# A change to a kernel

A Trainium2 kernel in raw Bass. Each change is traced through the code before it is run; then its result is given, and at the end why.

## The inputs

From the reference program:

~~~python
D_MODEL = 1024
BATCH = 1
SEQ = 1024
DEPTH = 2
ROPE_THETA = 10000.0
NORM_EPS = 1e-6
Q_BLOCK = 128
DIFF_HEADS = 4
DIFF_HEAD_DIM = 64
DIFF_QK_WIDTH = DIFF_HEADS * 2 * DIFF_HEAD_DIM
DIFF_WIDTH = DIFF_HEADS * 2 * DIFF_HEAD_DIM
DIFF_SUBLN_EPS = 1e-5
MLA_HEADS = 4
MLA_NOPE_DIM = 64
MLA_ROPE_DIM = 32
MLA_V_DIM = 64
MLA_Q_RANK = 256
MLA_KV_RANK = 128
MLA_WIDTH = MLA_HEADS * MLA_V_DIM
RET_HEADS = 4
RET_QK_DIM = 64
RET_V_DIM = 64
RET_CHUNK = 128
RET_QK_WIDTH = RET_HEADS * RET_QK_DIM
RET_WIDTH = RET_HEADS * RET_V_DIM
RET_GN_EPS = 1e-6
MIX_WIDTH = DIFF_WIDTH + MLA_WIDTH + RET_WIDTH
IN_SIZES = (DIFF_QK_WIDTH, DIFF_QK_WIDTH, DIFF_WIDTH,
            MLA_Q_RANK, MLA_KV_RANK, MLA_ROPE_DIM,
            RET_QK_WIDTH, RET_QK_WIDTH, RET_WIDTH, RET_WIDTH)
IN_COLS = sum(IN_SIZES)
FFN_HIDDEN = -(-8 * D_MODEL // (3 * 256)) * 256
kernel_name = "hybrid_diff_mla_retention_block"
_drawn_inputs = setup_inputs
def setup_inputs(seed: int = 0) -> dict:
    key = jax.random.key(seed)
    ks = jax.random.split(key, 24)
    f32 = jnp.float32
    L = DEPTH
    def dense(k, shape, fan_in):
        return jax.random.normal(k, shape, f32) * (fan_in ** -0.5)
    def gain(k, shape):
        return 1.0 + 0.01 * jax.random.normal(k, shape, f32)
    x = jax.random.normal(ks[0], (BATCH, SEQ, D_MODEL), f32)
    positions = (jnp.arange(SEQ, dtype=jnp.int32)[None, :]
                 + jax.random.randint(ks[1], (BATCH, 1), 0, 1024, dtype=jnp.int32))
    return {
        "x": x,
        "positions": positions,
        "attn_norm": gain(ks[2], (L, D_MODEL)),
        "w_in": dense(ks[3], (L, D_MODEL, IN_COLS), D_MODEL),
        "diff_lam_q1": 0.1 * jax.random.normal(ks[4], (L, DIFF_HEAD_DIM), f32),
        "diff_lam_k1": 0.1 * jax.random.normal(ks[5], (L, DIFF_HEAD_DIM), f32),
        "diff_lam_q2": 0.1 * jax.random.normal(ks[6], (L, DIFF_HEAD_DIM), f32),
        "diff_lam_k2": 0.1 * jax.random.normal(ks[7], (L, DIFF_HEAD_DIM), f32),
        "diff_subln": gain(ks[8], (L, 2 * DIFF_HEAD_DIM)),
        "mla_q_norm": gain(ks[9], (L, MLA_Q_RANK)),
        "mla_w_uq": dense(ks[10], (L, MLA_Q_RANK, MLA_HEADS * (MLA_NOPE_DIM + MLA_ROPE_DIM)), MLA_Q_RANK),
        "mla_kv_norm": gain(ks[11], (L, MLA_KV_RANK)),
        "mla_w_ukv": dense(ks[12], (L, MLA_KV_RANK, MLA_HEADS * (MLA_NOPE_DIM + MLA_V_DIM)), MLA_KV_RANK),
        "ret_gn_w": gain(ks[13], (L, RET_WIDTH)),
        "ret_gn_b": 0.01 * jax.random.normal(ks[14], (L, RET_WIDTH), f32),
        "w_out": dense(ks[15], (L, MIX_WIDTH, D_MODEL), MIX_WIDTH),
        "ffn_norm": gain(ks[16], (L, D_MODEL)),
        "w_gate": dense(ks[17], (L, D_MODEL, FFN_HIDDEN), D_MODEL),
        "w_up": dense(ks[18], (L, D_MODEL, FFN_HIDDEN), D_MODEL),
        "w_down": dense(ks[19], (L, FFN_HIDDEN, D_MODEL), FFN_HIDDEN),
        "final_norm": gain(ks[20], (D_MODEL,)),
    }
def setup_inputs(seed=0):
    import zlib
    import numpy as np
    out = dict(_drawn_inputs(seed))
    spreads = {}
    factors = {'attn_norm': 3.706,
     'diff_subln': 7.842,
     'mla_q_norm': 8.0,
     'mla_kv_norm': 8.0,
     'ret_gn_w': 8.0,
     'ret_gn_b': 8.0,
     'ffn_norm': 6.233,
     'final_norm': 5.914}
    for name, (base, spread) in spreads.items():
        noise = np.random.default_rng([zlib.crc32(name.encode()), seed]).standard_normal(out[name].shape)
        drawn = base * np.exp(spread * noise) if base else spread * noise
        out[name] = jnp.asarray(drawn.astype(out[name].dtype))
    for name, factor in factors.items():
        out[name] = (out[name] * factor).astype(out[name].dtype)
    return out
~~~

## The kernel

This version passes the check below. Parts that the changes do not touch are left out, as marked.

~~~python
import math
from contextlib import ExitStack
import numpy as np
import concourse.bass as bass
from concourse import mybir
F32 = mybir.dt.float32
F32R = mybir.dt.float32r
I32 = mybir.dt.int32
ALU = mybir.AluOpType
ACT = mybir.ActivationFunctionType
AX_X = mybir.AxisListType.X
P = 128
DEPTH = 2
SEQ = 1024
D = 1024
T = SEQ // P
KD = D // P
DESC = range(T - 1, -1, -1)
DIFF_HEADS, DIFF_DIM = 4, 64
MLA_HEADS, NOPE, ROPE, MLA_V = 4, 64, 32, 64
# ... lines 21 to 27 left out
KH = KD // 2
DIFF_W = DIFF_HEADS * 2 * DIFF_DIM
# ... lines 30 to 35 left out
MIX_RET = DIFF_W + MLA_HEADS * MLA_V
# ... lines 37 to 41 left out
Z_MLA, Z_RET, Z_UNITS = 4 * T, 5 * T, 7 * T
ROPE_RET = 4 * T
ATT_UNITS = DIFF_HEADS * T + MLA_HEADS * T
def groups_of_four(t):
# ... lines 46 to 52 stand in the diff
    return [u for u in (a + T - 1,) if 0 <= u < DIFF_HEADS * T]
def mla_roped(u):
    return 1 if u < 2 else 2 if u < 6 else 3
def mla_scaled(u):
    return u // 4 + 1
DIFF_STEPS = range(-T, DIFF_HEADS * T + 2)
def diff_rings():
    ring, after = 2 * KD, {}
    for a in DIFF_STEPS:
        if 0 <= a - 1 < DIFF_HEADS * T:
            ring += groups_of_four(T - 1 - (a - 1) % T)
        for u in diff_transposes(a):
# ... lines 65 to 74 stand in the diff
    inv_sum=ATT_UNITS, lam_ratio=DIFF_HEADS * T, p_ready=DIFF_HEADS * T, pv_done=ATT_UNITS, o_free=ATT_UNITS,
    o_sq=DIFF_HEADS * T, o_ms=3 * DIFF_HEADS * T, o_rr=DIFF_HEADS * T, o_out=ATT_UNITS,
    mix_out0=8 * ATT_UNITS, mix_out1=8 * ATT_UNITS,
    m_sq=T, m_sq2=T, m_ms=2, m_rstd=2, m_kab=2, m_krope=3, u_done=T, m_nope=T, m_vhi=T, m_qab=T, u_free=T,
# ... lines 79 to 131 left out
def hybrid_block_kernel(nc, x, positions, attn_norm, w_in, diff_lam_q1, diff_lam_k1, diff_lam_q2, diff_lam_k2,
# ... lines 133 to 141 left out
    KB = 1024
    HT, WSLOT, XREG, EREG, MREG, CREG = 0, 64 * KB, 128 * KB, 160 * KB, 176 * KB, 200 * KB
    def sb(name, shape, dt, at):
        return nc.alloc_sbuf_tensor_at(name, shape, dt, offset=base + at)
# ... lines 146 to 151 left out
    slots = [WSLOT, WSLOT + 32 * KB]
    w_diff = [weight(f"w_diff{i}", [P, KD, 3 * P], slots[i]) for i in range(2)]
    w_mla = weight("w_mla", [P, KD, MLA_COLS], slots[0])
    w_uq = weight("w_uq", [P, Q_RANK // P, MLA_HEADS * MLA_QK], slots[1])
    w_ukv = weight("w_ukv", [P, MLA_HEADS * (NOPE + MLA_V)], slots[1] + 8 * KB)
    w_ret = weight("w_ret", [P, KD, 4 * P], slots[0])
    w_o = [weight(f"w_o{i}", [P, KD, 512], slots[i]) for i in range(2)]
    fw = [{name: weight(f"fw{m}_{name}", [P, KH, P], (slots[0], XREG + 16 * KB)[m] + 4 * KB * i)
           for i, name in enumerate(("a11", "s2", "a12", "s3", "s1", "a22", "s4"))} for m in range(2)]
    fw_a21 = [sb(f"fw_a21_{m}", [P, KH, P], F32, slots[0] + (28 + 2 * m) * KB) for m in range(2)]
    X = sb("X", [P, T, D], F32, XREG)
# ... lines 163 to 169 left out
    mk_hi = sb("mk_hi", [MLA_QK, SEQ], F32R, XREG + 8 * KB)
    mk_lo = sb("mk_lo", [MLA_QK, SEQ], F32R, XREG + 12 * KB)
    m_v = sb("m_v", [P, T, MLA_HEADS, 2, MLA_V], F32R, XREG + 16 * KB)
    pt_hi = sb("pt_hi", [P, T, P], F32R, EREG)
# ... lines 174 to 181 stand in the diff
    d_mx = [sb(f"d_mx{i}", [P, P], F32, MREG + 22 * KB + 512 * i) for i in range(2)]
    d_sum = [sb(f"d_sum{i}", [P, P], F32, MREG + 20 * KB + 512 * i) for i in range(2)]
    m_sum = [sb(f"m_sum{i}", [P, MLA_V], F32, slots[1] + 8 * KB + 256 * i) for i in range(2)]
    square_out = sb("square_out", [P, P], F32, MREG + 17 * KB)
    m_q = sb("m_q", [P, T, MLA_HEADS, MLA_QK], F32, MREG)
    m_k = sb("m_k", [P, T, MLA_HEADS, MLA_QK], F32, MREG + 12 * KB)
    m_z = sb("m_z", [P, T, MLA_COLS], F32, slots[1] + 16 * KB)
    ct_hi = [sb(f"ct_hi{i}", [P, 3, P], F32R, slots[1] + (12, 29)[i] * KB) for i in range(2)]
    ct_lo = [sb(f"ct_lo{i}", [P, 3, P], F32R, slots[1] + (12, 29)[i] * KB + 1536) for i in range(2)]
    mk_a = sb("mk_a", [P, T, 2, 16], F32, EREG + 11 * KB)
    mk_b = sb("mk_b", [P, T, 2, 16], F32, EREG + 15 * KB)
    mq_a = sb("mq_a", [P, MLA_HEADS, 2, 16], F32, EREG + 5120)
    mq_b = sb("mq_b", [P, MLA_HEADS, 2, 16], F32, EREG + 5632)
    m_square = sb("m_square", [P, Q_RANK], F32, MREG + 21 * KB)
    decay = sb("decay", [P, RET_PAIRS, 2 * P], F32, EREG)
    gn_w = sb("gn_w", [P, RET_W], F32, EREG + 2 * KB)
    gn_b = sb("gn_b", [P, RET_W], F32, EREG + 3 * KB)
    rt_hi = [sb(f"rt_hi{i}", [P, 3, P], F32R, HT + 12 * KB + 1536 * i) for i in range(3)]
    rt_lo = [sb(f"rt_lo{i}", [P, 3, P], F32R, HT + 17 * KB + 1536 * i) for i in range(3)]
    rk_hi = [sb(f"rk_hi{i}", [P, P], F32R, EREG + 10 * KB + 512 * i) for i in range(2)]
    rk_lo = [sb(f"rk_lo{i}", [P, P], F32R, EREG + 11 * KB + 512 * i) for i in range(2)]
    rv = [sb(f"rv{i}", [P, 2, 2, RET_DIM], F32R, HT + (22 + i) * KB) for i in range(5)]
    r_z = [sb(f"r_z{n}", [P, 4 * P], F32, slots[1] + (16 + 2 * n) * KB if n < T else
# ... lines 205 to 227 left out
    low, high = slice(0, KH), slice(KH, KD)
# ... lines 229 to 268 left out
    ident = keep("ident", [P, P])
# ... lines 270 to 316 left out
    assert taken[0] <= 184, taken[0]
    assert base + at[0] <= nc.sbuf_usable_end, at[0] - CREG
# ... lines 319 to 321 left out
    with ctx:
        ctx.enter_context(nc.allow_non_contiguous_dma(reason="columns of gains and positions, a few KB"))
        banks = ctx.enter_context(nc.psum_tensor("banks", [P, 8, 512], F32))
        S = {name: ctx.enter_context(nc.semaphore(name)) for name in PER}
# ... lines 326 to 328 left out
        SCORE = [banks[:, 0:2, :].rearrange("p b n -> p (b n)"), banks[:, 2:4, :].rearrange("p b n -> p (b n)")]
        Z_BANK, O_BANK = 4, 7
        def z_bank(u):
            return O_BANK if u < T and u % 2 else Z_BANK
        TR_BANKS = (5, 6)
        NORM_BANKS = (4, 5, 6, 7)
        RET_INNER, RET_STATE, RET_OUT = (0, 1), 7, (2, 3)
        def tokens(t, n=1):
            return slice(t * P, (t + n) * P)
        def tile_of(unit):
            return T - 1 - unit % T
# ... lines 340 to 345 stand in the diff
        ROUND_RET = (0, 17)
        FINAL_POOL = 4
        NORM_TILES = (4, 5, 6, 7, 0, 1, 2, 3)
        def slot(chunk):
# ... lines 350 to 352 left out
        def _(sp):
            sp.dma_start(consts[:], const_dram).then_inc(S["const_in"], 16)
            sp.dma_start(ident[:], const_dram[:, C_IDENT:C_IDENT + P]).then_inc(S["const_in"], 16)
# ... lines 356 to 363 left out
            with sp.Fori(0, DEPTH) as L:
# ... lines 365 to 426 left out
                sp.wait_ge(S["pv_done"], L * PER["pv_done"] + ATT_UNITS)
# ... lines 428 to 435 left out
                sp.sem_inc(S["passed"], 1)
                sp.wait_ge(S["tr_done"], L * PER["tr_done"] + RING - 2 * 2 * KD - RET_UNITS + T + 2)
                load_out(1)
                sp.wait_ge(S["x_saved"], L * PER["x_saved"] + 16)
                sp.sem_inc(S["passed"], 1)
                for half in range(2):
                    sp.wait_ge(S["tr_done"], L * PER["tr_done"] + RING - NORM2_RINGS - 2 * KD + (half + 1) * KD)
# ... lines 443 to 462 left out
                sp.sem_inc(S["passed"], 1)
                sp.wait_ge(S["tr_done"], L * PER["tr_done"] + RING)
# ... lines 465 to 531 left out
        def _(pe):
# ... lines 533 to 535 left out
            def products(bank, pairs, first=True, last=True, resumes=False):
                mm = None
                for i, (lhsT, rhs) in enumerate(pairs):
                    mm = pe.matmul(bank, lhsT, rhs, start=first and i == 0, stop=last and i == len(pairs) - 1,
# ... lines 540 to 543 left out
            with pe.Fori(0, DEPTH) as L:
                ring, freed = [0], [0]
# ... lines 546 to 549 left out
                def take_ring(n_banks=2):
                    r = ring[0]
                    if r - n_banks + 1 > freed[0]:
                        pe.wait_ge(S["tr_free"], L * PER["tr_free"] + r - n_banks + 1)
                    ring[0] += 1
                    return banks[:, (TR_BANKS if n_banks == 2 else NORM_BANKS)[r % n_banks], :]
# ... lines 556 to 562 left out
                def project(u, t, chunk, w, n, parts=(0, 1)):
# ... lines 564 to 571 left out
                    for part in parts:
                        pairs = [pair for k in range(part * KD // 2, (part + 1) * KD // 2) for pair in
                                 split((ht_hi[:, k, tokens(t)], ht_lo[:, k, tokens(t)]), (w[0][:, k, :], w[1][:, k, :]))]
                        mm = products(bank, pairs, first=part == 0, last=part == 1)
# ... lines 576 to 585 left out
                def diff_transpose(u):
# ... lines 587 to 590 left out
                    tr.then_inc(S["tr_done"], 1)
                    assert qk_ring[u] == ring[0]
                def diff_scores(a):
                    t = tile_of(a)
                    if a % T == 0:
                        pe.wait_ge(S["tr_free"], L * PER["tr_free"] + qk_ring[a + T - 1])
                    for m in range(2):
# ... lines 598 to 600 left out
                        for c in range(0, (t + 1) * P, 512):
# ... lines 602 to 604 left out
                            mm = products(SCORE[m][:, c:c + n], [(dq_hi[:, m, tokens(t)], keys), (dq_lo[:, m, tokens(t)], keys)],
                                          last=not diagonal)
                        mm = pe.matmul(SCORE[m][:, tokens(t)], ident_r[:], mask_r[:], start=False, stop=True)
                        mm.then_inc(S["s_done"], 1)
                def weighted(bank, hi, lo, v, width):
                    for kb, v_kb in enumerate(v):
                        pe.matmul(bank[:, 0:2 * width], hi[:, kb, :], v_kb.rearrange("p c d -> p (c d)"), start=kb == 0, stop=False)
                        mm = pe.matmul(bank[:, 0:width], lo[:, kb, :], v_kb[:, 0, :], start=False, stop=kb == len(v) - 1)
                    mm.then_inc(S["pv_done"], 1)
                def transpose_probs(tile, t):
                    for b in range(0, t + 1, 4):
# ... lines 616 to 618 left out
                        tr.then_inc(S["tr_done"], 1)
# ... lines 620 to 625 left out
                def diff_output(a):
# ... lines 627 to 629 left out
                    if a >= 1:
                        pe.wait_ge(S["o_free"], L * PER["o_free"] + a)
                    if p_ring[a] > freed[0]:
                        pe.wait_ge(S["tr_free"], L * PER["tr_free"] + p_ring[a])
# ... lines 634 to 636 left out
                def mla_transpose_latents(u):
# ... lines 638 to 641 left out
                    tr.then_inc(S["tr_done"], 1)
                    ct_ring[u] = ring[0]
                ct_ring = {}
                def mla_up(u):
# ... lines 646 to 650 left out
                    if u == 0:
                        pe.wait_ge(S["s_exp"], L * PER["s_exp"] + 2 * DIFF_HEADS * T)
                    pe.wait_ge(S["tr_free"], L * PER["tr_free"] + ct_ring[u])
# ... lines 654 to 679 left out
                def mla_transpose(u):
# ... lines 681 to 687 left out
                    pe.transpose(bank[0:MLA_QK, P:2 * P], m_k[:, T - 1 - t, h, :], ident[:]).then_inc(S["tr_done"], 1)
                    mqk_ring[u] = ring[0]
                mqk_ring, mp_ring = {}, {}
                def mla_scores(a):
                    t = tile_of(a)
                    j = 2 * DIFF_UNITS + a
                    if a % T == 0:
                        pe.wait_ge(S["tr_free"], L * PER["tr_free"] + mqk_ring[a + T - 1])
# ... lines 696 to 703 left out
                def mla_probs(a):
                    if 0 <= a < MLA_UNITS:
                        pe.wait_ge(S["s_exp"], L * PER["s_exp"] + 2 * DIFF_UNITS + a + 1)
                        transpose_probs(mexpo[a % 2], tile_of(a))
                        mp_ring[a] = ring[0]
                def mla_output(a):
                    if not 0 <= a < MLA_UNITS:
                        return
                    h, t = a // T, tile_of(a)
                    pe.wait_ge(S["o_free"], L * PER["o_free"] + DIFF_UNITS + a)
# ... lines 714 to 720 stand in the diff
                    if u < T + 2:
                        mla_up(u - 2)
                    if u >= 4:
                        mla_transpose(u - 4)
# ... lines 725 to 730 left out
                for a in MLA_STEPS:
                    if a < MLA_UNITS and a % T:
                        mla_scores(a)
                    ret_project(a, 0)
                    mla_probs(a - 1)
                    ret_project(a, 1)
# ... lines 737 to 742 stand in the diff
                    n = p * T + t
                    pe.wait_ge(S["r_xz"], L * PER["r_xz"] + n + 1)
                    bank = take_ring()
                    pe.transpose(bank[:, tokens(0)], r_rot[n][:, 0:2, :].rearrange("p a d -> p (a d)"), ident[:])
                    pe.transpose(bank[:, tokens(1)], r_rot[n][:, 2:4, :].rearrange("p a d -> p (a d)"), ident[:])
                    pe.transpose(bank[:, tokens(2)], r_xzt[n % 3][:, 0:2, :].rearrange("p a d -> p (a d)"), ident[:])\
                        .then_inc(S["tr_done"], 1)
                    ret_ready[n] = ring[0]
                ret_ready = {}
                def ret_inner(p, t):
                    n = p * T + t
                    pe.wait_ge(S["tr_free"], L * PER["tr_free"] + ret_ready[n])
# ... lines 755 to 757 left out
                    for j in range(2):
                        at_ = slice(64 * j, 64 * j + 64)
                        mm = products(banks[:, RET_INNER[j], 0:P], split((hi[at_, 1, :], lo[at_, 1, :]), (hi[at_, 0, :], lo[at_, 0, :])))
                    mm.then_inc(S["ri_done"], 1)
# ... lines 762 to 770 left out
                def ret_output(p, t):
# ... lines 772 to 780 left out
                    for j in range(2):
# ... lines 782 to 785 left out
                        for i, (hi, lo, sides) in enumerate(operands):
                            pe.matmul(banks[:, RET_OUT[j], 0:P].rearrange("p (c d) -> p c d", c=2), hi, sides, start=i == 0, stop=False)
                            mm = pe.matmul(banks[:, RET_OUT[j], 0:64], lo, sides[:, 0, :], start=False, stop=i == len(operands) - 1)
                    mm.then_inc(S["ro_done"], 1)
                pe.wait_ge(S["s_exp"], L * PER["s_exp"] + PER["s_exp"])
                pe.wait_ge(S["o_free"], L * PER["o_free"] + PER["o_free"])
# ... lines 792 to 817 left out
                def transpose_last_tile():
                    pe.wait_ge(S["n_xn"], L * PER["n_xn"] + 2 * T)
                    for c in range(2):
# ... lines 821 to 823 left out
                        tr.then_inc(S["tr_done"], 1)
                    assert ring[0] == RING
                def gate_up(g, has_before):
                    for m in range(2):
                        order = gu_order(not has_before and m == 0)
                        for i, p in enumerate(order):
# ... lines 830 to 851 left out
                            if not has_before and m == 1 and p == 1:
                                pe.wait_ge(S["tr_free"], L * PER["tr_free"] + RING - 1)
# ... lines 854 to 862 left out
                for i in range(DN_STEPS):
# ... lines 864 to 876 left out
                    for j in range(4):
                        mm = products(banks[:, (4 if p in (6, 7, 4) else 0) + j, :],
# ... lines 879 to 882 left out
        def _(act):
# ... lines 884 to 890 left out
            with act.Fori(0, DEPTH) as L:
                ring = [0]
# ... lines 893 to 971 left out
                def diff_exponentials(a):
                    if 0 <= a < DIFF_UNITS:
                        for m in range(2):
                            if a >= 2:
                                act.wait_ge(S["pv_done"], L * PER["pv_done"] + a - 1)
# ... lines 977 to 985 left out
                def mla_high(u):
# ... lines 987 to 989 left out
                    act.activation(ct_hi[u % 2][:].rearrange("p b n -> p (b n)"), banks[:, TR_BANKS[r % 2], 0:3 * P], ACT.Copy).then_inc(S["tr_hi"], 1)
                def mla_up(u):
                    t = tile_of(u)
                    act.wait_ge(S["u_done"], L * PER["u_done"] + u + 1)
                    if u == 5:
                        act.wait_ge(S["mix_out0"], L * PER["mix_out0"] + 16 * DIFF_HEADS * T // 2)
                        act.wait_ge(S["mix_out1"], L * PER["mix_out1"] + 16 * DIFF_HEADS * T // 2)
                    qb = banks[:, 2 * (u % 2), 0:MLA_HEADS * MLA_QK].rearrange("p (h d) -> p h d", h=MLA_HEADS)
                    kvb = banks[:, 2 * (u % 2) + 1, :].rearrange("p (h d) -> p h d", h=MLA_HEADS)
                    act.activation(m_v[:, t, :, 0, :], kvb[:, :, NOPE:], ACT.Copy).then_inc(S["m_vhi"], 1)
# ... lines 1000 to 1028 left out
                def mla_qk(u):
# ... lines 1030 to 1033 left out
                    act.activation(mk_hi[:, tokens(t)], bank[:, P:2 * P], ACT.Copy).then_inc(S["tr_hi"], 1)
# ... lines 1035 to 1050 left out
                def ret_scaled(n):
                    act.wait_ge(S["rope_sum"], L * PER["rope_sum"] + ROPE_RET + n + 1)
                    if n >= 3:
                        act.wait_ge(S["tr_done"], L * PER["tr_done"] + ret_ring + n - 2)
# ... lines 1055 to 1069 left out
                def ret_high(n):
# ... lines 1071 to 1073 left out
                    act.activation(rt_hi[n % 3][:].rearrange("p b n -> p (b n)"), banks[:, TR_BANKS[r % 2], 0:3 * P], ACT.Copy)\
                        .then_inc(S["tr_hi"], 1)
# ... lines 1076 to 1084 left out
                for a in MLA_STEPS:
                    if 0 <= a - 1 < MLA_UNITS:
                        high_probs(DIFF_UNITS + a - 1, tile_of(a - 1), mpt_hi[(a - 1) % 2], 1)
                    if 0 <= a < MLA_UNITS:
                        exponentials(2 * DIFF_UNITS + a, mexpo[a % 2][:, 0:(tile_of(a) + 1) * P], a, 0, tile_of(a))
                    if a in ret_unit_at:
# ... lines 1091 to 1096 stand in the diff
                        if 0 <= a - ROUND_RET[p] < PARTS:
                            weights(CH_RET + p, [a - ROUND_RET[p]])
                    if a > MLA_UNITS:
                        n = a - MLA_UNITS - 1
# ... lines 1101 to 1124 left out
                def evict_rows(dst, blocks, n=512):
                    for k in blocks:
                        r = round_ring()
                        st = act.activation(dst[:, k % KH, 0:n], banks[:, NORM_BANKS[r % 4], 0:n], ACT.Copy, scale=ffn_gain[:, k:k + 1])
                        st.then_inc(S["tr_free"], 1)
# ... lines 1130 to 1132 left out
                for t in range(T):
                    square_rows(1, t, t, "out_add", T + t + 1)
                    if t == T - 3:
                        act.wait_ge(S["x_kept0"], L * PER["x_kept0"] + PER["x_kept0"])
                        evict_rows(f11, range(KH))
                        act.wait_ge(S["tr_free"], L * PER["tr_free"] + RING - NORM2_RINGS + KH)
                        h_high(1, f11[:])
                    if t == T - 2:
                        evict_rows(f21, range(KH, KD))
                        act.wait_ge(S["tr_free"], L * PER["tr_free"] + RING - NORM2_RINGS + 2 * KH)
                        h_high(2, f21[:])
                def evict_last_tile():
# ... lines 1145 to 1153 left out
                    act.wait_ge(S["tr_free"], L * PER["tr_free"] + RING - 1)
# ... lines 1155 to 1234 left out
        def _(dve):
            dve.sem_inc(S["x_done"], X_CREDIT)
            dve.sem_inc(S["db_sum"], SUM_CREDIT)
# ... lines 1238 to 1250 left out
            table_step(dve.tensor_scalar(turns[:], ang[:], 1.0 / (2 * math.pi), magic, ALU.mult, ALU.add))
            table_step(dve.tensor_scalar(turns[:], turns[:], magic, None, ALU.subtract))
            left = 2 * math.pi
            for bits in (5, 13, 30, 50):
                part = round(left * 2.0 ** bits) / 2.0 ** bits
                left -= part
                table_step(dve.scalar_tensor_tensor(red[:], turns[:], -part, ang[:] if bits == 5 else red[:], ALU.mult, ALU.add))
            top = float(np.nextafter(np.float32(math.pi), np.float32(0)))
            table_step(dve.tensor_scalar(red[:], red[:], top, -top, ALU.min, ALU.max))
            table_step(dve.scalar_tensor_tensor(cosarg[:], red[:], -1.0, red[:], ALU.mult, ALU.max))
# ... lines 1261 to 1270 stand in the diff
                        dve.wait_ge(S["n_rstd"], L * PER["n_rstd"] + roots)
                        dve.tensor_scalar(halves[t // 4][:, t % 4, :], X[:, t, :], row_rstd[:, t:t + 1], None, ALU.mult)\
                            .then_inc(S["n_xn"], 1)
                def low_rows(half, gain, blocks=range(KD)):
                    for k in blocks:
# ... lines 1276 to 1279 left out
                        if gain is None:
                            lo = dve.tensor_tensor(ht_lo[:, k, at_], bank, hi, ALU.subtract)
                        else:
                            lo = dve.scalar_tensor_tensor(ht_lo[:, k, at_], bank, gain[:, k:k + 1], hi, ALU.mult, ALU.subtract)
                        lo.then_inc(S["tr_free"], 1)
# ... lines 1285 to 1288 left out
                low_rows(1, attn_gain, range(4, KD))
                low_rows(0, attn_gain)
                for m in range(2):
                    if m:
                        dve.wait_ge(S["lam"], L * PER["lam"] + 1)
                    dve.tensor_tensor_reduce(lam_prod[:], lam_vec[:, 2 * m, :], lam_vec[:, 2 * m + 1, :], 1.0, 0.0, ALU.mult,
                                             ALU.add, lam_sum[:, m:m + 1]).then_inc(S["lam"], 1)
                dve.wait_ge(S["lam"], L * PER["lam"] + 3)
                dve.tensor_tensor(neg_lam[:], lam_exp[:, 1:2], lam_exp[:, 0:1], ALU.subtract).then_inc(S["lam"], 1)
                dve.wait_ge(S["lam"], L * PER["lam"] + 4)
                dve.tensor_tensor(neg_lam[:], neg_lam[:], lam_const[:, 0:1], ALU.subtract)
                dve.tensor_scalar(subln[:], subln[:], lam_const[:, 1:2], None, ALU.mult).then_inc(S["lam"], 1)
                dve.wait_ge(S["lam"], L * PER["lam"] + 5)
# ... lines 1302 to 1317 left out
                def diff_low(u):
# ... lines 1319 to 1324 left out
                    dve.tensor_tensor(low, bank[64:P, 1], low.bitcast(F32), ALU.subtract).then_inc(S["tr_free"], 1)
# ... lines 1326 to 1344 left out
                def low_probs(t, hi=pt_hi, lo=pt_lo):
                    for b in range(0, t + 1, 4):
                        r = low_ring()
                        n = min(4, t + 1 - b)
                        dve.tensor_tensor(lo[:, b:b + n, :], banks[:, TR_BANKS[r % 2], 0:n * P].rearrange("p (b n) -> p b n", n=P),
                                          hi[:, b:b + n, :].bitcast(F32), ALU.subtract).then_inc(S["tr_free"], 1)
                def diff_take(a):
                    if 0 <= a < DIFF_UNITS:
                        dve.wait_ge(S["pv_done"], L * PER["pv_done"] + a + 1)
# ... lines 1354 to 1356 left out
                def take_output(dst, bank, width):
                    dve.tensor_reduce(dst, bank[:, 0:2 * width].rearrange("p (c d) -> p d c", c=2), AX_X, ALU.add).then_inc(S["o_free"], 1)
# ... lines 1359 to 1373 left out
                def mla_low_latents(u):
                    r = low_ring()
                    dve.tensor_tensor(ct_lo[u % 2][:].rearrange("p b n -> p (b n)"), banks[:, TR_BANKS[r % 2], 0:3 * P],
                                      ct_hi[u % 2][:].rearrange("p b n -> p (b n)").bitcast(F32), ALU.subtract).then_inc(S["tr_free"], 1)
# ... lines 1378 to 1397 left out
                def mla_up(u):
                    t = tile_of(u)
                    dve.wait_ge(S["m_nope"], L * PER["m_nope"] + u + 1)
                    qb = banks[:, 2 * (u % 2), 0:MLA_HEADS * MLA_QK].rearrange("p (h d) -> p h d", h=MLA_HEADS)
                    kvb = banks[:, 2 * (u % 2) + 1, :].rearrange("p (h d) -> p h d", h=MLA_HEADS)
# ... lines 1403 to 1405 left out
                    dve.tensor_tensor(mq_a[:], qr, cos_m[:, t, :].unsqueeze(1).unsqueeze(1).to_broadcast([P, MLA_HEADS, 2, 16]), ALU.mult)
                    dve.tensor_tensor(mq_b[:], qr[:, :, ::-1, :], sin_m[:, t].unsqueeze(1).to_broadcast([P, MLA_HEADS, 2, 16]),
                                      ALU.mult).then_inc(S["m_qab"], 1)
                    dve.tensor_tensor(m_v[:, t, :, 1, :], kvb[:, :, NOPE:], m_v[:, t, :, 0, :].bitcast(F32), ALU.subtract).then_inc(S["u_free"], 1)
                def mla_low(u):
                    t = tile_of(u)
                    r = low_ring()
                    bank = banks[0:MLA_QK, TR_BANKS[r % 2], :]
                    dve.scalar_tensor_tensor(mq_lo[:, tokens(t)], bank[:, 0:P], MLA_SCALE, mq_hi[:, tokens(t)].bitcast(F32),
                                             ALU.mult, ALU.subtract)
                    dve.tensor_tensor(mk_lo[:, tokens(t)], bank[:, P:2 * P], mk_hi[:, tokens(t)].bitcast(F32), ALU.subtract)\
                        .then_inc(S["tr_free"], 1)
                def mla_sum(a):
                    if 0 <= a < MLA_UNITS:
                        dve.wait_ge(S["s_exp"], L * PER["s_exp"] + 2 * DIFF_UNITS + a + 1)
                        if a >= 4:
                            dve.wait_ge(S["o_out"], L * PER["o_out"] + DIFF_UNITS + a - 3)
                        dve.reciprocal(inv_sum[:, a % 4, 0:1], exp_sum[:, a % 2, 0:1]).then_inc(S["inv_sum"], 1)
# ... lines 1424 to 1431 stand in the diff
                    if u <= T:
                        mla_low_latents(u - 1)
                    if u < T + 2:
                        mla_up(u - 2)
# ... lines 1436 to 1448 left out
                def ret_low(n):
                    r = low_ring()
                    dve.tensor_tensor(rt_lo[n % 3][:].rearrange("p b n -> p (b n)"), banks[:, TR_BANKS[r % 2], 0:3 * P],
                                      rt_hi[n % 3][:].rearrange("p b n -> p (b n)").bitcast(F32), ALU.subtract).then_inc(S["tr_free"], 1)
# ... lines 1453 to 1471 left out
                def ret_moments(n):
# ... lines 1473 to 1476 left out
                    dve.tensor_reduce(r_sum[b][:], banks[:, RET_OUT[0]:RET_OUT[1] + 1, 0:P].rearrange("p j (c d) -> p j d c", c=2),
                                      AX_X, ALU.add).then_inc(S["r_take"], 1)
# ... lines 1479 to 1483 left out
                    dve.sem_inc(S["passed"], 1)
# ... lines 1485 to 1496 left out
                for a in MLA_STEPS:
                    mla_take(a - 3)
                    if a < MLA_UNITS and a % T:
                        negated_max(2 * DIFF_UNITS + a, a, 0, tile_of(a))
                    if 0 <= a - 1 < MLA_UNITS:
# ... lines 1502 to 1507 stand in the diff
                    if a - 1 in ret_unit_at:
                        ret_rotate(ret_unit_at[a - 1])
                    if a > MLA_UNITS:
                        ret_low_v(a - MLA_UNITS - 1)
# ... lines 1512 to 1522 left out
                def gu_sums(m, g, has_before):
# ... lines 1524 to 1528 left out
                    dve.tensor_tensor(s1, fw_a21[m][:], a22, ALU.add).then_inc(S["f_sum"], 1)
# ... lines 1530 to 1540 left out
                for q in range(2 * T):
# ... lines 1542 to 1546 left out
                    dve.tensor_tensor(X[:, t, cols], X[:, t, cols], banks[:, q % 4, :], ALU.add).then_inc(S["out_add"], 1)
# ... lines 1548 to 1563 left out
                def sums_of_halves():
                    dve.wait_ge(S["tr_free"], L * PER["tr_free"] + RING - 2 - KH)
                    h_sum(1, t1, f12, f11, early)
                    dve.wait_ge(S["tr_free"], L * PER["tr_free"] + RING - 2)
                    dve.wait_ge(S["tr_done"], L * PER["tr_done"] + RING)
# ... lines 1569 to 1572 left out
                    st.then_inc(S["tr_free"], 1)
                    dve.wait_ge(S["h_f32"], L * PER["h_f32"] + 1)
                    h_sum(3, t1, f12, f11, late)
                    dve.wait_ge(S["tr_free"], L * PER["tr_free"] + RING - 1)
# ... lines 1577 to 1594 left out
                def gate_up(g, has_before, has_next):
                    for m in range(2):
# ... lines 1597 to 1604 left out
                        dve.tensor_tensor(u2[m][:], u1[m][:], b[1], ALU.add).then_inc(S["u_s2"], 1)
# ... lines 1606 to 1611 left out
                        dve.tensor_tensor(u3[m][:], u1[m][:], b[1], ALU.add).then_inc(S["u_s3"], 1)
# ... lines 1613 to 1620 left out
                        dve.tensor_tensor(u1[m][:], u3[m][:], b[2], ALU.add).then_inc(S["u_u1"], 1)
# ... lines 1622 to 1708 left out
        def _(pool):
# ... lines 1710 to 1713 left out
            with pool.Fori(0, DEPTH) as L:
                def inverse_roots(norm, groups, done):
                    squared = norm * T
                    for i, (start, end) in enumerate(groups):
                        cols = slice(start, end)
                        squared += end - start
                        if norm:
                            pool.wait_ge(S["n_xn"], L * PER["n_xn"] + T)
                        pool.wait_ge(S["n_sq"], L * PER["n_sq"] + squared)
                        pool.sem_inc(S["passed"], 1)
                        pool.tensor_scalar(row_ms[:, cols], row_ss[:, cols], 1.0 / D, NORM_EPS, ALU.mult, ALU.add).then_inc(S["n_ms"], 1)
                        pool.wait_ge(S["n_ms"], L * PER["n_ms"] + done + i + 1)
                        inverse_root(row_rstd[:, cols], row_ms[:, cols]).then_inc(S["n_rstd"], 1)
# ... lines 1727 to 1747 left out
                def diff_rotation(u):
                    if not 0 <= u < DIFF_UNITS:
                        return
                    if u >= 2:
                        pool.wait_ge(S["tr_done"], L * PER["tr_done"] + qk_ring[u - 2])
                    rotation(u, rope_a[u % 2], rope_b[u % 2], qk_rot[u % 2], 2).then_inc(S["rope_sum"], 1)
                def diff_root(a):
# ... lines 1755 to 1758 left out
                    pool.sem_inc(S["passed"], 1)
                    pool.tensor_scalar(o_ms[:, b], o_ss[:, b], 1.0 / (2 * DIFF_DIM), SUBLN_EPS, ALU.mult, ALU.add).then_inc(S["o_ms"], 1)
# ... lines 1761 to 1770 left out
                def mla_roots(half):
                    units = slice(4 * half, 4 * half + 4)
                    pool.wait_ge(S["m_sq"], L * PER["m_sq"] + 4 * half + 4)
                    pool.sem_inc(S["passed"], 1)
                    pool.tensor_scalar(m_msq[:, 0, units], m_ss[:, 0, units], 1.0 / Q_RANK, NORM_EPS, ALU.mult, ALU.add)
                    pool.tensor_scalar(m_msq[:, 1, units], m_ss[:, 1, units], 1.0 / KV_RANK, NORM_EPS, ALU.mult, ALU.add).then_inc(S["m_ms"], 1)
# ... lines 1777 to 1779 left out
                def mla_k_rotation(units, kab):
# ... lines 1781 to 1783 left out
                    pool.tensor_tensor(m_k[:, units, :, NOPE:], a, b, ALU.add).then_inc(S["m_krope"], 1)
                def mla_q_rotation(t):
                    u = T - 1 - t
                    pool.wait_ge(S["m_qab"], L * PER["m_qab"] + u + 1)
                    pool.tensor_tensor(m_q[:, t, :, NOPE:], mq_a[:].rearrange("p h s d -> p h (s d)"), mq_b[:].rearrange("p h s d -> p h (s d)"),
                                       ALU.add).then_inc(S["m_qrope"], 1)
                for a in DIFF_STEPS:
# ... lines 1791 to 1802 left out
                    elif a == (CH_UKV - 2) * T + 1:
                        pool.wait_ge(S["w_in1"], L * PER["w_in1"] + 16 * 10)
                        pool.sem_inc(S["passed"], 1)
# ... lines 1806 to 1810 left out
                pool.wait_ge(S["pv_done"], L * PER["pv_done"] + DIFF_UNITS)
# ... lines 1812 to 1814 left out
                pool.wait_ge(S["mix_out0"], L * PER["mix_out0"] + 16 * DIFF_HEADS * T // 2)
                pool.wait_ge(S["mix_out1"], L * PER["mix_out1"] + 16 * DIFF_HEADS * T // 2)
                mla_k_rotation(slice(6, T), 2)
                for u in range(3, T):
                    mla_q_rotation(tile_of(u))
                for step in range(MLA_UNITS + 3):
                    a = step - 3
# ... lines 1822 to 1828 stand in the diff
                        n = ret_unit_at[step - 1]
                        pool.wait_ge(S["rope_ab"], L * PER["rope_ab"] + ROPE_RET + n + 1)
                        pool.tensor_tensor(r_rot[n], r_ab[0][:].rearrange("p v s d -> p v (s d)"),
                                           r_ab[1][:].rearrange("p v s d -> p v (s d)"), ALU.add).then_inc(S["rope_sum"], 1)
# ... lines 1833 to 1850 left out
                def ret_root(n):
                    b = n % 2
                    pool.wait_ge(S["r_mv"], L * PER["r_mv"] + n + 1)
                    pool.sem_inc(S["passed"], 1)
                    pool.tensor_scalar(r_ms[:, b, :], mv[:, b, :, 1], GN_EPS, None, ALU.add).then_inc(S["r_ms"], 1)
                    pool.wait_ge(S["r_ms"], L * PER["r_ms"] + n + 1)
                    inverse_root(r_rs[:, b, :], r_ms[:, b, :]).then_inc(S["r_rstd"], 1)
                def ret_finish(n):
# ... lines 1859 to 1865 left out
                    pool.tensor_tensor(r_mx[b][:], r_mx[b][:], gn_b[:, cols], ALU.add).then_inc(S["r_gb"], 1)
# ... lines 1867 to 1894 left out
                def add_down(p):
# ... lines 1896 to 1898 left out
                    for j in range(4):
                        pool.wait_ge(S[taken], L * PER[taken] + j + 1)
                        if p == 6:
                            pool.tensor_tensor(X[:, j, 512:D], X[:, j, 512:D], d_s2[:, j, :], ALU.add).then_inc(S["d_x12"], 1)
                        else:
                            for cols in (slice(0, 512), slice(512, D)):
                                pool.tensor_tensor(X[:, 4 + j, cols], X[:, 4 + j, cols], d_s1[:, j, :], ALU.add).then_inc(S["d_x2"], 1)
# ... lines 1906 to 1908 left out
            for i, t in enumerate(NORM_TILES):
                col = slice(t, t + 1)
                pool.wait_ge(S["f_sq"], i + 1)
                pool.tensor_scalar(row_ms[:, col], row_ss[:, col], 1.0 / D, NORM_EPS, ALU.mult, ALU.add).then_inc(S["f_ms"], 1)
# ... lines 1913 to 1940 left out
~~~

## The check

Each version is built for the chip and then run in the instruction-level simulator with its race detector on. The run must end, and the outputs must be finite and agree with the reference within bounds. A version can fail by a data race, a semaphore race, a deadlock, NaN or inf, wrong values, a read of memory that it has not written, or a refusal by the build. The simulator fills memory that was never written with NaN and refuses most reads of bytes that still belong to an earlier tile. The race detector takes semaphore waits and drains, with what follows from them, as order. Queue order serves between TensorE's matmuls and transposes, except in the row-tile case below; on another engine it does not order a compute instruction's write after an earlier compute instruction's read, whatever the distance. It also counts as data races, when nothing orders them, two engines on one PSUM bank and 32-partition quadrant, reads included; two matmuls from different row tiles of one tiling mode into one bank and quadrant; and two Pool instructions in which different Q7 cores both read or both write the same 16 partitions, the cores being counted from each operand's start partition. A wait on an engine's compute instruction covers its earlier compute instructions. Most reads of SBUF or PSUM bytes last written under another tensor's name are refused, padding included.

## Change 1, to the kernel above

~~~diff
--- before.py
+++ after.py
@@ -46,7 +46,7 @@
     return (t + 4) // 4
 PT_RINGS = sum(groups_of_four(t) for t in range(T))
 NORM2_RINGS = 2 * KD + 2
-RING = 2 * KD + 4 * (T + PT_RINGS) + (T + 4 * (T + PT_RINGS)) + 2 * T + 2 * KD + NORM2_RINGS
+RING = 2 * KD + 4 * (T + PT_RINGS) + (T + 4 * (2 * T + PT_RINGS)) + 2 * T + 2 * KD + NORM2_RINGS
 PARTS = 4
 V_SLOTS = T + 2
 def diff_transposes(a):
@@ -65,10 +65,21 @@
             ring += 1
             after[u] = ring
     return after
+def mla_back_rings():
+    ring, back = 2 * KD + DIFF_HEADS * (T + PT_RINGS) + 2 * T, {}
+    for a in range(MLA_HEADS * T + 3):
+        if 0 <= a - 1 < MLA_HEADS * T:
+            ring += groups_of_four(T - 1 - (a - 1) % T)
+        if 0 <= a - 3 < MLA_HEADS * T:
+            ring += 1
+            back[a - 3] = ring
+        if a + T < MLA_HEADS * T:
+            ring += 1
+    return back
 PER = dict(
     params_in=16 * 8, ret_in=16 * 3, x_saved=16, x_back0=16, x_back1=16, mix_in=16,
     w_in0=16 * (3 + 3 + 1 + 4 + 4 + 1), w_in1=16 * (3 + 3 + 4 + 1), w_gain=1, w_hi=PARTS * CHUNKS, w_lo=CHUNKS,
-    lam=5, n_sq=2 * T, n_ms=5, n_rstd=5, n_xn=2 * T, tr_done=RING, tr_hi=RING - NORM2_RINGS, tr_free=RING - 1,
+    lam=5, n_sq=2 * T, n_ms=5, n_rstd=5, n_xn=2 * T, tr_done=RING, tr_hi=RING - NORM2_RINGS - MLA_HEADS * T, tr_free=RING - 1,
     z_done=Z_UNITS, z_free=Z_UNITS, rope_ab=6 * T, rope_sum=6 * T, v_hi=6 * T,
     s_done=2 * DIFF_HEADS * T + MLA_HEADS * T, s_max=2 * DIFF_HEADS * T + MLA_HEADS * T,
     s_exp=2 * DIFF_HEADS * T + MLA_HEADS * T,
@@ -174,8 +185,9 @@
     pt_lo = sb("pt_lo", [P, T, P], F32R, EREG + 4 * KB)
     expo = [sb("expo0", [P, 2, SEQ], F32, EREG + 8 * KB), sb("expo1", [P, 2, SEQ], F32, MREG)]
     mexpo = [sb(f"mexpo{i}", [P, SEQ], F32, EREG + (8 + 4 * i) * KB) for i in range(2)]
-    mpt_hi = [pt_hi, sb("mpt_hi1", [P, T, P], F32R, slots[1])]
-    mpt_lo = [pt_lo, sb("mpt_lo1", [P, T, P], F32R, slots[1] + 4 * KB)]
+    mpt = [sb(f"mpt{i}", [P, T, 2, P], F32R, (EREG, slots[1])[i]) for i in range(2)]
+    mpt_hi, mpt_lo = ([x[:, :, c, :] for x in mpt] for c in range(2))
+    m_out = [sb(f"m_out{i}", [P, P], F32, slots[1] + 10 * KB + 512 + 512 * i) for i in range(2)]
     rope_a = [sb(f"rope_a{i}", [P, 4, 2, 32], F32, MREG + (8 + i) * KB) for i in range(2)]
     rope_b = [sb(f"rope_b{i}", [P, 4, 2, 32], F32, MREG + (10 + i) * KB) for i in range(2)]
     qk_rot = [sb(f"qk_rot{i}", [P, 4, 2, 64], F32, MREG + (12 + 2 * i) * KB) for i in range(2)]
@@ -340,6 +352,7 @@
         DIFF_UNITS = DIFF_HEADS * T
         qk_ring = diff_rings()
         MLA_UNITS = MLA_HEADS * T
+        back_ring = mla_back_rings()
         MLA_STEPS = range(MLA_UNITS + 3)
         RET_UNITS = RET_PAIRS * T
         ret_unit_at = {(7 if n < T else 13) + n: n for n in range(RET_UNITS)}
@@ -714,7 +727,16 @@
                     if mp_ring[a] > freed[0]:
                         pe.wait_ge(S["tr_free"], L * PER["tr_free"] + mp_ring[a])
                         freed[0] = mp_ring[a]
-                    weighted(banks[:, O_BANK, :], mpt_hi[a % 2], mpt_lo[a % 2], [m_v[:, kb, h] for kb in range(t + 1)], MLA_V)
+                    for kb in range(t + 1):
+                        mm = pe.matmul(banks[:, O_BANK, 0:2 * P], m_v[:, kb, h].rearrange("p c d -> p (c d)"),
+                                       mpt[a % 2][:, kb].rearrange("p c n -> p (c n)"), start=kb == 0, stop=kb == t)
+                    mm.then_inc(S["pv_done"], 1)
+                def mla_back(a):
+                    if 0 <= a < MLA_UNITS:
+                        pe.wait_ge(S["o_free"], L * PER["o_free"] + DIFF_UNITS + a + 1)
+                        bank = take_ring()
+                        pe.transpose(bank[:, 0:P], m_out[a % 2][:], ident[:]).then_inc(S["tr_done"], 1)
+                        assert back_ring[a] == ring[0]
                 for u in range(3, T + 4):
                     if u <= T:
                         mla_transpose_latents(u - 1)
@@ -737,6 +759,7 @@
                     mla_output(a - 2)
                     if a < MLA_UNITS and a % T == 0:
                         mla_scores(a)
+                    mla_back(a - 3)
                     if a + T < MLA_UNITS:
                         mla_transpose(a + T)
                 def ret_transpose(p, t):
@@ -1091,6 +1114,8 @@
                         n = ret_unit_at[a]
                         act.wait_ge(S["z_done"], L * PER["z_done"] + Z_RET + n + 1)
                         act.activation(r_z[n][:], banks[:, Z_BANK, :], ACT.Copy).then_inc(S["z_free"], 1)
+                    if 0 <= a - 3 < MLA_UNITS:
+                        ring[0] += 1
                     if a + T < MLA_UNITS:
                         mla_qk(a + T)
                     for p in range(RET_PAIRS):
@@ -1261,10 +1286,11 @@
             table_step(dve.tensor_scalar(cosarg[:], cosarg[:], -1.0, math.pi / 2, ALU.mult, ALU.add))
             dve.wait_ge(S["tab_act"], 1)
             with dve.Fori(0, DEPTH) as L:
-                ring = [0]
+                ring, high = [0], [0]
                 def low_ring():
                     ring[0] += 1
-                    dve.wait_ge(S["tr_hi"], L * PER["tr_hi"] + ring[0])
+                    high[0] += 1
+                    dve.wait_ge(S["tr_hi"], L * PER["tr_hi"] + high[0])
                     return ring[0] - 1
                 def scale_rows(tiles, roots, halves=(rows, rows1)):
                     for t in tiles:
@@ -1424,8 +1450,14 @@
                 def mla_take(a):
                     if 0 <= a < MLA_UNITS:
                         dve.wait_ge(S["pv_done"], L * PER["pv_done"] + DIFF_UNITS + a + 1)
+                        take_output(m_out[a % 2][:], banks[:, O_BANK, :], P)
+                def mla_back(a):
+                    if 0 <= a < MLA_UNITS:
+                        ring[0] += 1
+                        dve.wait_ge(S["tr_done"], L * PER["tr_done"] + ring[0])
                         dve.wait_ge(S["o_out"], L * PER["o_out"] + DIFF_UNITS + a - 1)
-                        take_output(m_sum[a % 2][:], banks[:, O_BANK, :], MLA_V)
+                        dve.tensor_reduce(m_sum[a % 2][:], banks[:, TR_BANKS[(ring[0] - 1) % 2], 0:P].rearrange("p (c d) -> p d c", c=2), AX_X, ALU.add)\
+                            .then_inc(S["tr_free"], 1)
                 mla_up(0)
                 mla_latents(1)
                 for u in range(3, T + 4):
@@ -1502,6 +1534,7 @@
                         low_probs(tile_of(a - 1), mpt_hi[(a - 1) % 2], mpt_lo[(a - 1) % 2])
                     if a < MLA_UNITS and a % T == 0:
                         negated_max(2 * DIFF_UNITS + a, a, 0, tile_of(a))
+                    mla_back(a - 3)
                     if a + T < MLA_UNITS:
                         mla_low(a + T)
                     mla_sum(a - 1)
@@ -1822,7 +1855,7 @@
                     if a >= 0:
                         pool.wait_ge(S["inv_sum"], L * PER["inv_sum"] + DIFF_UNITS + a + 1)
                         pool.wait_ge(S[f"mix_out{a % 2}"], L * PER[f"mix_out{a % 2}"] + 16 * ((DIFF_UNITS + a) // 2))
-                        pool.wait_ge(S["o_free"], L * PER["o_free"] + DIFF_UNITS + a + 1)
+                        pool.wait_ge(S["tr_free"], L * PER["tr_free"] + back_ring[a])
                         pool.tensor_tensor(m_mx[a % 2][:], m_sum[a % 2][:], inv_sum[:, a % 4, 0:1].to_broadcast([P, MLA_V]), ALU.mult)\
                             .then_inc(S["o_out"], 1)
                     if step - 1 in ret_unit_at:
~~~

### Trace

1. Hunks in order.
- `RING`: the MLA term becomes `T + 4 * (2 * T + PT_RINGS)`, 32 more rings.
- `mla_back_rings()` is new; `PER["tr_hi"]` subtracts 32.
- `mpt0/1` [P, T, 2, P] F32R replace the hi/lo pairs; `m_out0/1` sit at slots[1]+10.5 KB and +11 KB.
- PE: one matmul per kb into bank 7, columns 0:256, then a transpose `mla_back` into a ring bank (5 or 6), called at step a for unit a-3.
- ACT: skips a ring number for each back unit.
- DVE: separate `high` counter; `mla_take` writes `m_out`; `mla_back` reduces the ring bank into `m_sum` and increments `tr_free`.
- Pool: the `o_free` wait becomes `tr_free` at `back_ring[a]`.

2. Algebra and shapes. The stationary operand is `m_v[:, kb, h]` as [128 keys, 2·64]; the moving operand is `mpt[:, kb]` as [128 keys, 2·128]. `lhsT.T @ rhs` gives partitions (v-part, d) and columns (p-part, token), which is 256 fp32 = 1 KB of one 2 KB bank. The reduce over c in "p (c d) -> p d c" with width P sums hi and lo probabilities into `m_out` [128, 128]. The transpose gives [token, (v-part, d)], and the second reduce with c=2 gives [token, 64]. This is the old result plus the lo·lo term. Both matmul operands are F32R; the transpose has F32 input, identity and bank. Each DVE reduce has one PSUM input and an SBUF F32 output. Legal and numerically right.

3. Does every view match its bytes? `mpt_hi` is c=0 and `mpt_lo` is c=1. The inner list is built as the generator advances, so c is right, and `x` is local to the comprehension. `low_probs` writes `lo[:, b:b + n, :]` as a 3-D view against a 3-D bank view, so the 256-element block stride is expressible. The body of ACT's `high_probs` is left out; its output form is not seen. Size 8·2·128·4 = 8 KB equals the old pair at both bases.

4. Is anything read under an old name? Unit 0 has t=7: blocks 0..7 are written in hi and lo, and PE reads 0..7. Unit 1 has t=6: `mpt1` blocks 0..6 are written and read. Unit 31 has t=0: one block. PE reads only `range(t + 1)`, so no byte left by `pt_hi`, `w_uq` or an unwritten block is read. The first write of `mpt0` by ACT follows the `tr_done` of unit 0's transposes, which PE issues after `diff_output(31)`, the last reader of `pt_hi`.

5. Ring totals. `groups_of_four` gives 1,1,1,1,2,2,2,2, so `PT_RINGS` = 12. Before MLA steps: 16 + 4·20 = 96, plus 8 latent and 8 head-0 transposes = 112, which is the helper's start. Steps 0 and 1: probs(0) takes 2 → 2 further, transposes of units 8 and 9 add 1 each. Step 3 on PE: probs(2) of t=5 takes 2, then back(0), then transpose(11). The helper uses the same order, so `assert back_ring[a] == ring[0]` holds. At the end: 112 + 48 + 32 + 24 = 216; remaining 16 + 16 + 18 = 50; sum 266. RING = 16 + 80 + (8 + 112) + 16 + 16 + 18 = 266. Agreed.

6. Do the other engines keep that order? ACT at step a: high_probs(a-1), `ring[0] += 1` for 0 <= a-3 < 32, then `mla_qk`. DVE: low_probs(a-1), `mla_back(a-3)`, `mla_low(a + T)`. Both match PE. The last back, unit 31, is at step 34, which `range(MLA_UNITS + 3)` reaches. DVE's bank index `(ring[0] - 1) % 2` is PE's `r % 2`. The 32 additions keep both r%2 and r%4 for later rings.

7. tr_hi. ACT gives no increment for a back ring; DVE waits on `high[0]`, which is advanced only in `low_ring`. The total is 266 - 18 - 32 = 216 per layer, matching PER. Whether an omitted line uses a DVE ring number against `tr_hi` is not shown.

8. Ring bank reuse. `take_ring` for back at r waits `tr_free` ≥ r-1, so ring r-2 in the same bank is released. Its DVE release followed the `tr_hi` wait, so ACT's read is also over. For the next user of the bank, DVE's reduce increments `tr_free` after its read. ACT never touches a back bank. No collision on bank × quadrant.

9. Bank 7. PE's output(a+1) waits `o_free` ≥ 32+a+1, which is the increment of take(a). Take(a) waits `pv_done` ≥ 32+a+1, attached to the last matmul. `RET_STATE` = 7 comes after PE's wait for all of `o_free`. Ordered.

10. m_out. Its first write follows `pv_done` 33, hence all of PE's `mla_up` reads of `w_ukv`. Range 10.5–11.5 KB lies past `m_sum` (8–8.5 KB) and `mpt1` (0–8 KB), and before `ct_hi0` (12 KB). Names in the omitted allocations cannot be checked. PE reads after `o_free` 32+a+1. Rewrite for unit a at DVE step a+3: DVE back(a-2), at step a+1, already waited for the `tr_done` of PE's read of that slot. Closed for both slots.

11. m_sum. Write of unit a waits `o_out` ≥ 32+a-1, meaning Pool finished a-2, the last reader of the slot. Pool reads after `tr_free` ≥ `back_ring[a]`; in this phase only DVE increments `tr_free`, in ring order, so the count means that reduce. The dropped `o_free` wait is implied, since the PE transpose waited on it.

12. Could a wait cycle form? At step 10: PE probs(9), output(8) (needs o_free of take(7), first thing in DVE's step), back(7) (same take), transpose(18). DVE: take(7) needs output(7) from PE step 9; low_probs(9); back(7) needs PE's back(7) and `o_out` 38, Pool's unit 5. Pool unit 5 needs back(5) and `inv_sum` from earlier DVE steps. At a head start, step 8, DVE's `negated_max(8)` needs scores(8), which PE issues before back(5); scores(8) needs ring of transpose(15), released at DVE step 7. Step 34: take(31), then back(31), with nothing later required. No cycle.

13. Layer end. `load_out(1)` waits `tr_done` ≥ RING-32-16+10 = 228, past back ring 216, so PE's `m_out` reads are done; PE's ring-218 take needed `tr_free` ≥ 216 or more, covering DVE's last `m_sum` write. SP's order after Pool's last `m_sum` read rests on omitted lines and Pool's part is not moved relative to `o_out`. `ret_ring` in ACT is defined in an omitted line; RING-relative waits shift properly.

14. Forecast: it passes. The riskiest new access is the `m_out` rewrite two units later, closed by DVE's `tr_done` wait in `mla_back`. Remaining doubt is mainly in unseen users of the 10.5–11.5 KB bytes, the form of `high_probs`, and the definition of `ret_ring`.

Verdict before the run: it passes the check (chance of passing: 84 in 100).

### Result

The version passed the check. It also gave the right result on a Trainium2 chip.

## Why change 1 passed

A near version failed with a semaphore race:

~~~text
SemaphoreRace: DVE (I-14465) increments semaphore 119:tr_free from 121 to 122 and is not ordered after PE (I-4717)'s wait for it >= 121, which can be met by DVE (I-14457) (incremented it to 121) and also by this update: on hardware the wait may pass after either.
~~~

From that version to this one (the hunks that bear on the fault; 5 others are left out):

~~~diff
--- before.py
+++ after.py
@@ -1447,6 +1458,5 @@
                         dve.wait_ge(S["o_out"], L * PER["o_out"] + DIFF_UNITS + a - 1)
                         dve.tensor_reduce(m_sum[a % 2][:], banks[:, TR_BANKS[(ring[0] - 1) % 2], 0:P].rearrange("p (c d) -> p d c", c=2), AX_X, ALU.add)\
-                            .then_inc(S["m_back"], 1)
-                        dve.sem_inc(S["tr_free"], 1)
+                            .then_inc(S["tr_free"], 1)
                 mla_up(0)
                 mla_latents(1)
~~~

The easiest place to break was how DVE releases a back ring. `tr_free` is one count for many rings, so PE's wait for 121 must mean that ring 121 itself is released. By the code's ring order, ring 121 is the second group of `low_probs` for unit 2 and ring 122 is `mla_back(0)`.

This version hangs the release on the reduce: `.then_inc(S["tr_free"], 1)`. The Trainium skill's PSUM page says that engine-attached updates fire on completion, and that VectorE is strict FIFO. Increment 122 therefore follows 121.

The near version put `m_back` on the reduce and released with a bare `dve.sem_inc(S["tr_free"], 1)`. The same page says that a sequencer instruction waits only until earlier ones are dispatched. DVE's preceding `tr_done` wait for 122 does not help, because PE's back transpose needed only `tr_free` 120. The bare increment could thus supply the 121st count while the subtraction into `mpt_lo` was unfinished.

The message names exactly 121 and 122. I-14465 is likely that bare increment and I-14457 likely the subtraction. The PE wait is likely the one that `take_ring` makes for `mla_transpose(11)`. The one in `mla_output(2)` also asks for 121, but by the ring order PE has by then waited for 122 and 123 in `mla_probs(3)`. On a chip, passing early could let `mla_transpose(11)` overwrite the bank that the subtraction still reads (not run).

The trace in hindsight. The forecast was right. Step 11 came closest to the deciding point: "only DVE increments `tr_free`, in ring order". It did not say that this order depends on the increment riding on the reduce, so the near version's risk was closed only in part.

Step 8 is false in "Its DVE release followed the `tr_hi` wait". Late on, ring r-2 can itself be a back ring: before `mla_back(27)` it is that of `mla_back(26)`, whose release followed a `tr_done` wait. The bank is still safe, since ACT only skips that ring.

Steps 3, 4, 7, 10 and 13 leaned on left-out lines. The pass settles for this run the doubts about `high_probs`, `ret_ring` and users of the `m_out` bytes; the separate chip result was also right.

To carry over. When a change adds a release to a counting semaphore whose increments around it ride on one engine's compute instructions, check that the new increment also rides on that engine's releasing instruction, or is otherwise ordered after the increments that each wait counts or after the wait itself. A bare `sem_inc` behind it can supply an earlier release's count.
